# A change to a kernel

A Trainium2 kernel in Tile. Each change is traced through the code before it is run; then its result is given, and at the end why.

## The inputs

From the reference program:

~~~python
D_MODEL = 1024
BATCH = 1
SEQ = 1024
DEPTH = 2
GRID_W = 64
CTX_LEN = 256
NORM_EPS = 1e-6
GLA_HEADS = 4
GLA_DK = 64
GLA_DV = 128
GLA_KW = GLA_HEADS * GLA_DK
GLA_WIDTH = GLA_HEADS * GLA_DV
GLA_GATE_RANK = 16
GLA_TAU = 16.0
GLA_CHUNK = 64
SWA_HEADS = 8
SWA_KV_HEADS = 2
SWA_GROUP = SWA_HEADS // SWA_KV_HEADS
SWA_HD = 64
SWA_WIDTH = SWA_HEADS * SWA_HD
SWA_KVW = SWA_KV_HEADS * SWA_HD
WINDOW = 128
ATT_BLOCK = 128
ROPE_THETA = 10000.0
ROPE_AXIS_DIM = SWA_HD // 2
MIX_WIDTH = GLA_WIDTH + SWA_WIDTH
N_EXPERTS = 16
N_GROUPS = 4
EXPERTS_PER_GROUP = N_EXPERTS // N_GROUPS
TOP_K = 2
D_EXPERT = 512
MOE_BLOCK = 256
IN_SIZES = (GLA_KW, GLA_KW, GLA_WIDTH, GLA_WIDTH, GLA_GATE_RANK, GLA_GATE_RANK, SWA_WIDTH, SWA_KVW, SWA_KVW)
IN_COLS = sum(IN_SIZES)
kernel_name = 'hybrid_gla_swa_moe_dit_block'
_drawn_inputs = setup_inputs
def setup_inputs(seed: int = 0) -> dict:
    key = jax.random.key(seed)
    ks = jax.random.split(key, 24)
    f32 = jnp.float32
    D = D_MODEL
    def nrm(k, shape, s):
        return jax.random.normal(k, shape, f32) * s
    return {
        'x': nrm(ks[0], (BATCH, SEQ, D), 1.0),
        'c': nrm(ks[1], (BATCH, D), 1.0),
        'ctx': nrm(ks[2], (BATCH, CTX_LEN, D), 1.0),
        'c_ctx': nrm(ks[3], (D,), 1.0),
        'w_ada': nrm(ks[4], (DEPTH, D, 6 * D), 0.5 * D ** -0.5),
        'b_ada': nrm(ks[5], (DEPTH, 6 * D), 0.02),
        'norm1': 1.0 + nrm(ks[6], (DEPTH, D), 0.02),
        'norm2': 1.0 + nrm(ks[7], (DEPTH, D), 0.02),
        'w_in': nrm(ks[8], (DEPTH, D, IN_COLS), D ** -0.5),
        'gla_up_f': nrm(ks[9], (DEPTH, GLA_GATE_RANK, GLA_KW), GLA_GATE_RANK ** -0.5),
        'gla_bias_f': nrm(ks[10], (DEPTH, GLA_KW), 0.1),
        'gla_up_b': nrm(ks[11], (DEPTH, GLA_GATE_RANK, GLA_KW), GLA_GATE_RANK ** -0.5),
        'gla_bias_b': nrm(ks[12], (DEPTH, GLA_KW), 0.1),
        'gla_norm': 1.0 + nrm(ks[13], (DEPTH, GLA_WIDTH), 0.02),
        'swa_sink': nrm(ks[14], (DEPTH, SWA_HEADS), 1.0),
        'w_out': nrm(ks[15], (DEPTH, MIX_WIDTH, D), MIX_WIDTH ** -0.5),
        'w_router': nrm(ks[16], (D, N_EXPERTS), D ** -0.5),
        'b_router': nrm(ks[17], (N_EXPERTS,), 0.01),
        'w_gate': nrm(ks[18], (DEPTH, N_EXPERTS, D, D_EXPERT), D ** -0.5),
        'w_up': nrm(ks[19], (DEPTH, N_EXPERTS, D, D_EXPERT), D ** -0.5),
        'w_down': nrm(ks[20], (DEPTH, N_EXPERTS, D_EXPERT, D), D_EXPERT ** -0.5),
        'final_norm': 1.0 + nrm(ks[21], (D,), 0.02),
    }
def setup_inputs(seed=0):
    import zlib
    import numpy as np
    out = dict(_drawn_inputs(seed))
    spreads = {}
    factors = {'gla_norm': 3.634, 'swa_sink': 8.0, 'final_norm': 2.749}
    for name, (base, spread) in spreads.items():
        noise = np.random.default_rng([zlib.crc32(name.encode()), seed]).standard_normal(out[name].shape)
        drawn = base * np.exp(spread * noise) if base else spread * noise
        out[name] = jnp.asarray(drawn.astype(out[name].dtype))
    for name, factor in factors.items():
        out[name] = (out[name] * factor).astype(out[name].dtype)
    return out
~~~

## The kernel

This version passes the check below. Parts that the changes do not touch are left out, as marked.

~~~python
from contextlib import ExitStack
import numpy as np
import concourse.bacc as bacc
import concourse.bass as bass
import concourse.tile as tile
from concourse import mybir
from concourse.bass import ds
from concourse.bass_utils import run_bass_kernel_spmd
from concourse.masks import make_identity
F32 = mybir.dt.float32
F16 = mybir.dt.float16
BF16 = mybir.dt.bfloat16
I32 = mybir.dt.int32
AF = mybir.ActivationFunctionType
OP = mybir.AluOpType
AX = mybir.AxisListType
PSUM = bass.MemoryType.PSUM
DRAM = bass.MemoryType.DRAM
D = 1024
SEQ = 1024
CTX = 256
TOK = SEQ + CTX
DEPTH = 2
NLAT = 8
NT = 10
KD = 8
EPS = 1e-6
HEADS = 4
DK = 64
DV = 128
CHUNK = 64
TAU = 16.0
NCH = TOK // CHUNK
SH = 8
HD = 64
NE = 16
FF = 512
CAP = TOK
NVAR = (128, 160, 192, 224, 256)
C_GQ, C_GK, C_GV, C_GG, C_Z, C_SQ, C_SK = 0, 256, 512, 1024, 1536, 1568, 2080
W_UP = 1024.0
A_UP = 32.0
DOWN = 2.0 ** -15
P_UP = 4096.0
NEG = -1e30
def rope_tables():
    n = np.arange(SEQ)
    row = (n // 64).astype(np.float32)
    col = (n % 64).astype(np.float32)
    inv = np.float32(10000.0) ** (-(np.arange(16, dtype=np.float32) * np.float32(2.0) / np.float32(32)))
    ar = row[:, None] * inv[None, :]
    ac = col[:, None] * inv[None, :]
    s = np.float32(A_UP * DOWN)
    cos = np.concatenate([np.cos(ar), np.cos(ar), np.cos(ac), np.cos(ac)], 1) * s
    sin = np.concatenate([-np.sin(ar), np.sin(ar), -np.sin(ac), np.sin(ac)], 1) * s
    t = np.stack([cos, sin], 1).astype(np.float32)
    return np.ascontiguousarray(t.reshape(NLAT, 128, 2, 64).transpose(1, 0, 2, 3))
def body(tc, x, c, ctx, c_ctx, w_ada, b_ada, norm1, norm2, w_in, gla_up_f, gla_bias_f, gla_up_b,
# ... lines 59 to 61 left out
    PE, V, S, G = nc.tensor, nc.vector, nc.scalar, nc.gpsimd
# ... lines 63 to 66 left out
    def bcast(ap, n, parts=128):
        return bass.AP(tensor=ap.tensor, offset=ap.offset, ap=[[0, parts], [1, n]])
    root = ExitStack()
    pool = lambda name, bufs=1, **k: tc.tile_pool(name=name, bufs=bufs, reuse_waits="tile", **k)
    K = root.enter_context(pool("const"))
    dr = root.enter_context(pool("dram", space=DRAM))
    small = root.enter_context(pool("small", 3))
    gx = root.enter_context(pool("gx", 2))
    cur = {"phase": ""}
    def psum(st, **tags):
        for tag, (banks, bufs) in tags.items():
            cur["ps_" + tag] = st.enter_context(pool(f"ps_{tag}_{cur['phase']}", bufs, space=PSUM)), banks
    def ps_tile(tag):
        p, banks = cur["ps_" + tag]
        return p.tile([128, 512 * banks], F32, name="ps_" + tag)
    def tp_tile():
        return cur["ps_tp"][0].tile([128, 8, 128], F16, name="ps_tp")
    idh = K.tile([128, 128], F16, name="idh")
    make_identity(nc, idh)
    idf = K.tile([128, 128], F32, name="idf")
    make_identity(nc, idf)
    idb = K.tile([128, 128], BF16, name="idb")
    make_identity(nc, idb)
    def selmask(name, dt, base_val, fill, pattern, cm, base=0):
        t = K.tile([128, 128], dt, name=name)
        G.memset(t, base_val)
        G.affine_select(t, t, pattern=pattern, compare_op=OP.is_ge, fill=fill, base=base, channel_multiplier=cm)
        return t
# ... lines 95 to 97 left out
    ones = K.tile([128, 128], F16, name="ones")
    G.memset(ones, 1.0)
    mhalf = K.tile([128, 16], F32, name="mhalf")
    G.memset(mhalf, -0.5)
    posd = K.tile([128, 4], F32, name="posd")
    for j in range(4):
        G.memset(posd[:, j:j + 1], 4.0 - j)
    ebase = K.tile([128, NE], F32, name="ebase")
    G.iota(ebase, pattern=[[CAP, NE]], base=0, channel_multiplier=0, allow_small_or_imprecise_dtypes=True)
    x1dr = [dr.tile([TOK + 128, D], F32, name=f"x1dr{i}") for i in range(DEPTH)]
    h2dr = dr.tile([TOK, 2 * D], F16, name="h2dr")
    idxdr = [dr.tile([NE * CAP, 16], I32, name=f"idxdr{i}") for i in range(DEPTH)]
    moddr = dr.tile([DEPTH * 12, D], F32, name="moddr")
    qdr = dr.tile([NT, 128, 2, 512], F16, name="qdr")
    kdr = dr.tile([NT, 128, 4, 128], F16, name="kdr")
    vdr = dr.tile([NT, 128, 2, 128], F16, name="vdr")
    gdr = dr.tile([2, NT, 128, 256], F32, name="gdr")
    mixdr = dr.tile([NT, 2, 128, 4, 128], F16, name="mixdr")
# ... lines 116 to 119 left out
    crow = K0.tile([16, 128], F32, name="crow")
    dma(crow[0:8], c.rearrange("o (k p) -> (o k) p", p=128))
    dma(crow[8:16], c_ctx.rearrange("(k p) -> k p", p=128))
    cact = K0.tile([16, 128], F32, name="cact")
# ... lines 124 to 126 left out
    cT = K.tile([128, KD, 32], F32, name="cT")
# ... lines 128 to 130 left out
    def raw_tile():
        cur["n"] = (cur.get("n", 0) + 1) % len(cur["raw"])
        return cur["raw"][cur["n"]].tile([128, 2048], F32, name="raw")
    def ada_load(i, j, k, src=None):
        r = src.tile([128, 2048], F32, name="raw", bufs=1) if src else raw_tile()
        dma(r, w_ada[i, k * 128:(k + 1) * 128, j * 2048:(j + 1) * 2048])
        return r
    def ada_mm(ps, k, r, start, stop, pin=lambda q: q):
        for g in range(4):
            pin(PE.matmul(ps[32 * g:32 * g + 32], cT[:, k, :], r[:, g * 512:(g + 1) * 512], start=start, stop=stop,
                          tile_position=(0, 32 * g)))
    def ada_end(i, j, m, acc, tmp):
        rows = lambda t, q0=0, n=4: t[32 * q0:32 * q0 + 32 * n]
        bb = tmp()
        dma(bb, bass.AP(tensor=b_ada.tensor, offset=b_ada[i, j * 2048:].offset, ap=[[512, 4], [0, 32], [1, 512]]))
        V.tensor_add(m, acc, bb)
        if j != 1:
            nb = tmp()
            nrm = norm1 if j == 0 else norm2
            q0 = 2 if j == 0 else 0
            dma(rows(nb, q0, 2), bass.AP(tensor=nrm.tensor, offset=nrm[i].offset, ap=[[512, 2], [0, 32], [1, 512]]))
            V.scalar_tensor_tensor(rows(m, q0, 2), rows(m, q0, 2), 1.0, rows(nb, q0, 2), op0=OP.add, op1=OP.mult)
        for v in range(2):
            r0 = 12 * i + 6 * v + 2 * j
            dma(moddr[r0:r0 + 2].rearrange("q (h c) -> (q h) c", h=2), m.rearrange("(g v) c -> v g c", v=32)[v])
    def ada_steps(i, js, ap, ps_fn, n, pin=lambda q: q, src=None, tmp=None):
        tmp = tmp or (lambda: ap.tile([128, 512], F32, name="adab"))
        todo = [(j, k) for j in js for k in range(0, KD, n)]
        nxt = lambda: [ada_load(i, todo[0][0], todo[0][1] + u, src) for u in range(n)] if todo else None
        r = nxt()
        yield
        while todo:
            j, k = todo.pop(0)
            ps = ps_fn()
            for u in range(n):
                ada_mm(ps, k + u, r[u], u == 0, u == n - 1, pin)
            r = nxt()
            if k == 0:
                m = ap.tile([128, 512], F32, name="adam")
                V.tensor_copy(m, ps)
            else:
                V.tensor_add(m, m, ps)
            if k + n == KD:
                ada_end(i, j, m, m, tmp)
            yield
    def expert_loads(i, raws):
        def load(n, top=NE - 1):
            e, c_ = divmod(n, 6)
            if e > top:
                return
            r = raws[n % 4]
            if c_ < 4:
                src = (w_gate, w_up)[c_ % 2][i, e, 512 * (c_ // 2):512 * (c_ // 2) + 512]
                dma(r.rearrange("p (k c) -> p k c", k=4), src.rearrange("(k p) c -> p k c", p=128))
            else:
                dma(r.rearrange("p (k c) -> p k c", k=2),
                    w_down[i, e, 256 * (c_ - 4):256 * (c_ - 4) + 256].rearrange("(k p) c -> p k c", p=128))
        return load
    def load_mod(i, v, q):
        t = cur["mod"].tile([128, D], F32, name="mod")
        dma(t, bcast(moddr[12 * i + 6 * v + q], D))
        return t
    def rms_scale(ss, n, up, eps=EPS):
        k = ss.shape[1]
        v = small.tile([128, 16], F32, name="rs_v")
        V.tensor_scalar(v[:, :k], ss, 1.0 / (n * up * up), eps / (up * up), op0=OP.mult, op1=OP.add)
        r = small.tile([128, 16], F32, name="rs_r")
        G.tensor_tensor(r[:, :k], v[:, :k], mhalf[:, :k], OP.pow)
        return r[:, :k]
    def modnorm(p, xt, A, B, nb):
        h = p.tile([128, D], F32, name="lnh", bufs=nb)
        ss = small.tile([128, 1], F32, name="ln_ss")
        S.activation(h, xt, AF.Square, accum_out=ss)
        r = rms_scale(ss, D, A_UP)
        t = p.tile([128, D], F32, name="lnt", bufs=nb)
        V.scalar_tensor_tensor(t, xt, r, A, op0=OP.mult, op1=OP.mult)
        V.scalar_tensor_tensor(h, B, A_UP, t, op0=OP.mult, op1=OP.add)
        return h
    def transpose8(dst, src, eng):
        ps = tp_tile()
        for k in range(8):
            PE.transpose(ps[:, k], src[:, k * 128:(k + 1) * 128], idh)
        if eng is S:
            S.copy(dst, ps)
        else:
            V.tensor_copy(dst, ps)
    def split(hi, lo, raw, scale, pin=lambda q: q):
        pin(S.mul(hi, raw, scale))
        pin(V.scalar_tensor_tensor(lo, raw, scale, hi, op0=OP.mult, op1=OP.subtract))
    def load_w(pool_, i, cols, name="w"):
        n = sum(b - a for a, b in cols)
        wh = pool_.tile([128, KD, n], F16, name=name + "h")
        wl = pool_.tile([128, KD, n], F16, name=name + "l")
        r = raw_tile()
        rv = r[:, 0:KD * n].rearrange("p (k c) -> p k c", k=KD)
        o = 0
        for a, b in cols:
            dma(rv[:, :, o:o + b - a], w_in[i, :, a:b].rearrange("(k p) c -> p k c", p=128))
            o += b - a
        split(wh, wl, rv, W_UP)
        return wh, wl
    NPASS = ((0, 0), (0, 1), (1, 0))
    def attention(i, last, xs_tile):
        lat = list(range(NLAT))
        cx = [8, 9]
        qtiles = lat if last else lat + cx
        cur["phase"] = f"att{i}"
        st = ExitStack()
        st2 = ExitStack()
        psum(st, mm=(1, 2), tp=(1, 1), pz=(1, 1), pq=(2, 1), su=(2, 1))
        hp = st2.enter_context(pool(f"hT{i}", side="right"))
        hT = hp.tile([128, 2, KD, TOK], F16, name="hT")
        zT = hp.tile([96, TOK], F16, name="zT")
        wp = st2.enter_context(pool(f"w{i}", 3, side="right"))
        cur["raw"] = [gx]
        tp32_tile = lambda: cur["ps_tp"][0].tile([128, 4, 128], F32, name="ps_tp")
        def proj_tok(ps, t, w, c0, n):
            for a, (sh, sw) in enumerate([(p, k) for k in range(KD) for p in NPASS]):
                PE.matmul(ps, hT[:, sh[0], sw, t * 128:(t + 1) * 128], w[sh[1]][:, sw, c0:c0 + n],
                          start=a == 0, stop=a == 23)
        def proj_tr(ps, w, c0, n, t0, nt):
            for a, (sh, sw) in enumerate([(p, k) for k in range(KD) for p in NPASS]):
                PE.matmul(ps, w[sh[1]][:, sw, c0:c0 + n], hT[:, sh[0], sw, t0:t0 + nt],
                          start=a == 0, stop=a == 23)
        def proj_pairs(w, tiles):
            for t in tiles:
                ps = ps_tile("mm")
                for u in range(2):
                    proj_tok(ps[:, u * 256:(u + 1) * 256], t + u, w, 0, 256)
                yield t, ps
                step()
        pairs = [8, 0, 2, 4, 6]
        qpairs = [t for t in pairs if t in qtiles]
        groups = [(1024, 256, 0), (0, 512, 4), (512, 512, 12)]
        step = lambda: None
        with pool(f"mod{i}", 4) as mp, pool(f"ln{i}", 3) as lp, pool(f"gz{i}", 2) as gz:
            cur["mod"] = mp
            modA = [load_mod(i, v, 1) for v in range(2)]
            modB = [load_mod(i, v, 0) for v in range(2)]
            for n, t in enumerate(cx + lat):
                xt = xs_tile(t, lp)
                v = 1 if t in cx else 0
                h = modnorm(lp, xt, modA[v], modB[v], 3)
                ps = ps_tile(("pq", "su")[n % 2]).rearrange("p (k c) -> p k c", k=KD)
                for k in range(KD):
                    PE.transpose(ps[:, k], h[:, k * 128:(k + 1) * 128], idf)
                hs = hT[:, :, :, t * 128:(t + 1) * 128]
                S.copy(hs[:, 0], ps)
                V.tensor_sub(hs[:, 1], ps, hs[:, 0])
            wgz = [gz.tile([128, KD, 288], F16, name=f"wgz{hl}", bufs=1) for hl in range(2)]
# ... lines 281 to 284 left out
            def gate_out(p, t, gg):
                dma(gdr[p, t:t + 2].rearrange("u p c -> p u c"), gg)
            for t in pairs:
                c0 = 0 if t in qtiles else 256
                gg = gz.tile([128, 2, 256], F32, name="gg")
                pt = tp_tile()
                for u in range(2):
# ... lines 292 to 296 left out
                    z3 = gz.tile([128, 3, 32], F16, name="z3")
# ... lines 298 to 304 left out
            for t, ps in proj_pairs(w, qpairs):
                gg = gz.tile([128, 2, 256], F32, name="gg")
# ... lines 307 to 311 left out
        gmask = gk.tile([128, 2, 128], F32, name="gmask")
# ... lines 313 to 319 left out
        scanm = gk.tile([128, 512], F32, name="scanm")
        G.memset(scanm, 1.0)
        G.memset(scanm.rearrange("p (a b) -> p a b", b=CHUNK)[:, :, 0:1], 0.0)
        wup_raw = gt.tile([128, 512], F32, name="ga")[0:32].rearrange("p (a c) -> p a c", a=2)
# ... lines 324 to 326 left out
        wup = gk.tile([96, 2, 256], F16, name="wup")
# ... lines 328 to 330 left out
        gbias = gk.tile([128, 2, 2], F32, name="gbias")
# ... lines 332 to 334 left out
        def decay(p, t0, n, c0, d, dec):
# ... lines 336 to 338 left out
            a = gt.tile([128, 512], F32, name="ga")[:, :n]
            S.activation(a, pz[:, :n], AF.Abs, bias=bias)
            m = gt.tile([128, 512], F32, name="gm")[:, :n]
# ... lines 342 to 345 left out
            b = gt.tile([128, 512], F32, name="gb", bufs=2)[:, :n]
# ... lines 347 to 352 left out
            ep = gt.tile([128, 512], F32, name="gep", bufs=3)[:, :n]
# ... lines 354 to 357 left out
        def gla_local(p):
            w = load_w(wp, i, [(C_GQ + 128 * p, C_GQ + 128 * p + 128), (C_GK + 128 * p, C_GK + 128 * p + 128)])
            wv = load_w(wp, i, [(C_GV + 256 * p, C_GV + 256 * p + 256)])
            v32 = gk.tile([128, NT, 256], F32, name="v32")
            qin = gk.tile([128, 2, TOK], F32, name="qin")
            A = gk.tile([128, NT, 2, 128], F32, name="A")
            St = [gk.tile([128, NCH + 1, 128], F32, name=f"S{d}") for d in range(2)]
            dec = gk.tile([128, 2, NCH], F32, name="dec")
            D_ = [[decay(p, t0, n, c0, d, dec) for d in range(2)] for t0, n, c0 in groups[:1]]
            for gi, (t0, n, c0) in enumerate(groups):
# ... lines 368 to 387 left out
                for d in range(2):
# ... lines 389 to 392 left out
                    koT = gt.tile([128, 512], F32, name="koT", bufs=2)
# ... lines 394 to 405 left out
                if full:
                    for u in range(0, n // 128, 2):
# ... lines 408 to 416 left out
                        am = gt.tile([128, 4, 2, 128], F32, name="am", bufs=1)
# ... lines 418 to 423 left out
            F, B = St
# ... lines 425 to 430 left out
        def gla_out(p, loc):
            v32, qin, A, F, B = loc
            gnorm = gk.tile([128, 256], F32, name="gnorm")
            dma(gnorm, bcast(gla_norm[i, 256 * p:256 * p + 256], 256))
            for tl in ([8, 9], [0, 1], [2, 3], [4, 5], [6, 7]):
                if tl[0] not in qtiles:
                    continue
                gn = gs.tile([128, 2, 256], F32, name="gn", bufs=1)
# ... lines 439 to 457 left out
                sq = gt.tile([128, 2, 2, 128], F32, name="gb", bufs=2)
                S.activation(sq, pov[:, :, 0:2], AF.Square)
                ss = small.tile([128, 4], F32, name="oss")
                V.reduce_sum(ss.rearrange("p (h t) -> p h t", h=2), sq, axis=AX.X)
                rr = rms_scale(ss, DV, 1.0)
                og = gs.tile([128, 2, 256], F32, name="og", bufs=1)
# ... lines 464 to 473 left out
                gT = gs.tile([128, 2, 4, 128], F16, name="qt")
# ... lines 475 to 478 left out
        def rope_op(dst, tmp, ps, t, nh):
            cs = rtab[:, t, 0][:, None].to_broadcast([128, nh, 64])
            sn = rtab[:, t, 1].rearrange("p (a s d) -> p a s d", a=2, s=2)[:, None].to_broadcast([128, nh, 2, 2, 16])
            V.tensor_tensor(dst.rearrange("p (h d) -> p h d", h=nh), ps.rearrange("p (h d) -> p h d", h=nh), cs, OP.mult)
            V.tensor_tensor(tmp.rearrange("p (h a s d) -> p h a s d", h=nh, a=2, s=2),
                            ps.rearrange("p (h a s d) -> p h a s d", h=nh, a=2, s=2)[:, :, :, ::-1, :], sn, OP.mult)
            V.tensor_add(dst, dst, tmp)
        def swa_kv():
            w = load_w(wp, i, [(C_SK, C_SK + 256)])
            for t, ps in proj_pairs(w, pairs):
                pv = ps.rearrange("p (u c) -> p u c", u=2)
                vs = gs.tile([128, 2, 2, 128], F16, name="vs", bufs=1)
# ... lines 491 to 495 left out
                kd = gs.tile([128, 2, 2, 2, 2, 64], F16, name="qd", bufs=1)
                for u in range(2):
                    k32 = gs.tile([128, 256], F32, name="q32")[:, 0:128]
                    if t < NLAT:
                        k2 = gs.tile([128, 256], F32, name="q2", bufs=1)[:, 0:128]
# ... lines 501 to 510 left out
                qt = gs.tile([128, 8, 128], F16, name="qt")
# ... lines 512 to 514 left out
        def swa_q(g):
            w = load_w(wp, i, [(C_SQ + 256 * g, C_SQ + 256 * g + 256)])
            for t, ps in proj_pairs(w, qpairs):
                qd = gs.tile([128, 2, 4, 2, 64], F16, name="qd", bufs=1)
                for u in range(2):
                    q32 = gs.tile([128, 256], F32, name="q32")
                    if t < NLAT:
                        q2 = gs.tile([128, 256], F32, name="q2", bufs=1)
# ... lines 523 to 532 left out
                qt = gs.tile([128, 8, 128], F16, name="qt")
# ... lines 534 to 536 left out
        if i == 0:
            adp = st.enter_context(pool(f"ada{i}"))
            ada = ada_steps(0, (1, 2), adp, lambda: ps_tile("pz"), 1, tc.keep_in_program_order, adp,
                            lambda: gt.tile([128, 512], F32, name="ga"))
# ... lines 541 to 552 left out
    def mix_and_route(i, last, x_src, qtiles, rm, lay):
        T = len(qtiles)
# ... lines 555 to 559 left out
        kT = kv.tile([128, 2, 2, TOK], F16, name="kT")
        vsw = kv.tile([128, 2, NT, 128], F16, name="vsw")
        wop = st.enter_context(pool(f"wo{i}"))
        wo = [wop.tile([128, KD, D], F16, name=f"wo{hl}") for hl in range(2)]
# ... lines 564 to 576 left out
        sk8 = wop.tile([128, 2, SH], F32, name="sk8")
# ... lines 578 to 582 left out
        order = ([8, 9] if not last else []) + list(range(NLAT))
        for v in ((1, 0) if not last else (0,)):
            mods[v] = [load_mod(i, v, q) for q in (2, 4, 3)]
        Sg = rm.tile([128, NT, NE], F32, name="Sg")
        sp = st.enter_context(pool(f"sp{i}", 2))
        xp = st.enter_context(pool(f"xp{i}", 2))
        qscale = HD ** -0.5 / (A_UP * A_UP)
        TS = {}
        def start(t):
            qt = sp.tile([128, 2, 4, 128], F16, name="qt")
            dma(qt.rearrange("p a b c -> p a (b c)"), qdr[t])
            blocks = [8, 9] + ([] if t >= 8 else [u for u in (t - 1, t, t + 1) if 0 <= u < NLAT])
            nb = len(blocks)
            runs = []
            for b, u in enumerate(blocks):
                if runs and b % 4 and runs[-1][1] + runs[-1][2] == u * 128:
                    runs[-1][2] += 128
                else:
                    runs.append([b * 128, u * 128, 128])
            xt = xp.tile([128, D], F32, name="xt")
            dma(xt, x_src(t))
            mg = xp.tile([128, 2, 2, 2, 128], F16, name="mg")
            for p in range(2):
                dma(mg[:, p], mixdr[t, p].rearrange("p (a b) c -> p a b c", a=2))
            TS[t] = dict(qt=qt, blocks=blocks, nb=nb, runs=runs, P={}, xt=xt, mg=mg)
        def scores(t, j):
            z = TS[t]
            ps = [ps_tile("sc") for _ in range(2)]
            for g in range(2):
                ql = z["qt"][:, g, j]
                for o0, k0, n in z["runs"]:
                    ml = [(o0 + a - k0, mask_l if a < t * 128 else mask_r) for a in ((t - 1) * 128, (t + 1) * 128)
                          if k0 <= a < k0 + n and k0 < SEQ and t < NLAT]
                    PE.matmul(ps[g][:, o0:o0 + n], ql, kT[:, 0, g, k0:k0 + n], start=True, stop=False,
                              skip_group_check=True)
                    PE.matmul(ps[g][:, o0:o0 + n], ql, kT[:, 1, g, k0:k0 + n], start=False, stop=not ml,
                              skip_group_check=True)
                    for a, (mo, mk) in enumerate(ml):
                        PE.matmul(ps[g][:, mo:mo + 128], idb, mk, start=False, stop=a == len(ml) - 1,
                                  skip_group_check=True)
            z["ps"] = ps
        def softmax(t, j):
            z = TS[t]
            w = z["nb"] * 128
            ps = z["ps"]
            rmx = small.tile([128, 2], F32, name="rmx")
            for g in range(2):
                V.reduce_max(rmx[:, g:g + 1], ps[g][:, :w], axis=AX.X)
            nm = small.tile([128, 2], F32, name="nm")
            V.scalar_tensor_tensor(nm, rmx, -qscale, skv[:, 1, j], op0=OP.mult, op1=OP.min)
            l = small.tile([128, 2], F32, name="l")
            P = sp.tile([128, 1280], F32, name="P", bufs=3)[:, :2 * w]
            for g in range(2):
                S.activation(P[:, g * w:g * w + w], ps[g][:, :w], AF.Exp, bias=nm[:, g:g + 1], scale=qscale, accum_out=l[:, g:g + 1])
            es = small.tile([128, 2], F32, name="es")
            V.tensor_add(es, nm, skv[:, 0, j])
            S.activation(es, es, AF.Exp)
            V.tensor_add(l, l, es)
            V.tensor_scalar(l, l, 1.0 / P_UP, None, op0=OP.mult)
            V.reciprocal(l, l)
            for g in range(2):
                S.mul(P[:, g * w:g * w + w], P[:, g * w:g * w + w], l[:, g:g + 1])
            z["P"][j] = P
        def trans(t, j, part):
            z = TS[t]
            P = z["P"][j]
            n2 = 2 * z["nb"]
            if j == 0 and part == 0:
                z["PT"] = sp.tile([128, 10, 2, 4, 128], F16, name="PT", bufs=1)
            for b0 in (range(0, min(8, n2), 4) if part == 0 else range(8, n2, 4)):
                n = min(4, n2 - b0)
                tp = ps_tile("tp")
                for b in range(n):
                    PE.transpose(tp[:, 128 * b:128 * b + 128], P[:, (b0 + b) * 128:(b0 + b + 1) * 128], idf)
                v = tp[:, :128 * n].rearrange("p (b c) -> p b c", c=128)
                S.copy(z["PT"][:, b0:b0 + n, 0, j], v)
                V.tensor_sub(z["PT"][:, b0:b0 + n, 1, j], v, z["PT"][:, b0:b0 + n, 0, j])
        def pv(t):
            z = TS[t]
            po = ps_tile("po")
            seq = [(b, p) for b in range(z["nb"]) for p in NPASS]
            for a, (b, p) in enumerate(seq):
                for g in range(2):
                    PE.matmul(po[64 * g:64 * g + 64], vsw[:, p[1], z["blocks"][b], 64 * g:64 * g + 64],
                              z["PT"][:, g * z["nb"] + b, p[0]].rearrange("p j c -> p (j c)"),
                              start=a == 0, stop=a == len(seq) - 1, skip_group_check=True)
            mx = sp.tile([128, 2, 512], F16, name="mx")
            S.mul(mx[:, 0], po, 1.0 / P_UP)
            V.scalar_tensor_tensor(mx[:, 1], po, 1.0 / P_UP, mx[:, 0], op0=OP.mult, op1=OP.subtract)
            z["mx"] = mx
        def wout(t, half, part):
            z = TS[t]
            if part[0] == 0:
                z["wo"] = ps_tile("wo")
            hs = slice(half * 512, half * 512 + 512)
            for n in range(*part):
                kc, p = n // 3, NPASS[n % 3]
                if kc < 4:
                    l_ = z["mg"][:, kc // 2, p[0], kc % 2]
                else:
                    l_ = z["mx"][:, p[0], (kc - 4) * 128:(kc - 3) * 128]
                PE.matmul(z["wo"], l_, wo[p[1]][:, kc, hs], start=n == 0, stop=n == 23)
            if part[1] == 24:
                g1 = mods[1 if t >= 8 else 0][0]
                tm = xp.tile([128, 512], F32, name="tm", bufs=1)
                V.scalar_tensor_tensor(tm, z["wo"], DOWN, g1[:, hs], op0=OP.mult, op1=OP.mult)
                V.tensor_add(z["xt"][:, hs], z["xt"][:, hs], tm)
        def norm2_rows(t):
            z = TS[t]
            _, A2, B2 = mods[1 if t >= 8 else 0]
            dma(x1dr[i][t * 128:(t + 1) * 128], z["xt"])
            hp = xp.tile([128, 2, D], F16, name="hp", bufs=1)
            h = modnorm(xp, z["xt"], A2, B2, 1)
            S.copy(hp[:, 0], h)
            V.tensor_sub(hp[:, 1], h, hp[:, 0])
            dma(h2dr[t * 128:(t + 1) * 128], hp.rearrange("p a b -> p (a b)"))
            z["hp"] = hp
        def router(t):
            hp = TS.pop(t)["hp"]
            h2T = xp.tile([128, 2, KD, 128], F16, name="h2T", bufs=1)
            for hl in range(2):
                ps = cur["ps_tp"][0].tile([128, 8, 128], F16, name="ps_tp")
                for k in range(8):
                    PE.transpose(ps[:, k], hp[:, hl, k * 128:(k + 1) * 128], idh)
                if hl:
                    V.tensor_copy(h2T[:, hl], ps)
                else:
                    S.copy(h2T[:, hl], ps)
            pr = ps_tile("po")
            n = 0
            for k in range(KD):
                for p in NPASS:
                    PE.matmul(pr[:, 0:NE], h2T[:, p[0], k], wr[:, p[1], k], start=n == 0, stop=n == 23)
                    n += 1
            S.mul(Sg[:, t], pr[:, 0:NE], DOWN)
        R = rm.tile([128, NT + 1, NE], F16, name="R")
        V.memset(R[:, 0], 0.0)
        pos_of = {t: a for a, t in enumerate(order)}
        dest = rm.tile([128, NT, 2], I32, name="dest")
        wts = rm.tile([128, NT, 2], F32, name="wts")
        rp = st.enter_context(pool(f"rp{i}", 1))
        scat = []
        def route(tl):
            n = len(tl)
            t0 = tl[0]
            s = Sg[:, t0:t0 + n]
            S.activation(s, s, AF.Exp, scale=-1.0)
            V.tensor_scalar(s, s, 1.0, None, op0=OP.add)
            V.reciprocal(s, s)
            def tt(nm_, k=NE, dt=F32):
                return rp.tile([128, 4, k], dt, name=nm_)[:, :n]
            g4 = lambda a: a.rearrange("p n (g e) -> p (n g) e", g=4)
            bc4 = lambda a: a.rearrange("p n g -> p (n g)")[:, :, None].to_broadcast([128, 4 * n, 4])
            pb = posd[:, None].to_broadcast([128, 4 * n, 4])
            sb = tt("sb")
            V.tensor_tensor(sb, s, brt[:, None].to_broadcast([128, n, NE]), OP.add)
            def first_max(src, nm_):
                m = tt("m" + nm_, 4)
                V.reduce_max(m, src.rearrange("p n (g e) -> p n g e", g=4), axis=AX.X)
                o = tt("o" + nm_)
                V.tensor_tensor(g4(o), g4(src), bc4(m), OP.is_equal)
                V.tensor_tensor(g4(o), g4(o), pb, OP.mult)
                km = tt("k" + nm_, 4)
                V.reduce_max(km, o.rearrange("p n (g e) -> p n g e", g=4), axis=AX.X)
                V.tensor_tensor(g4(o), g4(o), bc4(km), OP.is_equal)
                return m, o
            m1, o1 = first_max(sb, "1")
            sb2 = tt("sb2")
            V.scalar_tensor_tensor(sb2, o1, NEG, sb, op0=OP.mult, op1=OP.add)
            m2, o2 = first_max(sb2, "2")
            gs_ = tt("gs", 4)
            V.tensor_add(gs_, m1, m2)
            gm_ = tt("gm", 1)
            V.reduce_max(gm_[:, :, 0], gs_, axis=AX.X)
            gq = tt("gq", 4)
            V.tensor_tensor(gq, gs_, gm_.to_broadcast([128, n, 4]), OP.is_equal)
            V.tensor_tensor(gq, gq, posd[:, None].to_broadcast([128, n, 4]), OP.mult)
            V.reduce_max(gm_[:, :, 0], gq, axis=AX.X)
            V.tensor_tensor(gq, gq, gm_.to_broadcast([128, n, 4]), OP.is_equal)
            V.tensor_tensor(g4(o1), g4(o1), bc4(gq), OP.mult)
            V.tensor_tensor(g4(o2), g4(o2), bc4(gq), OP.mult)
            M = tt("M", NE, F16)
            V.tensor_add(M, o1, o2)
            a0 = pos_of[t0]
            for u in range(n):
                V.tensor_add(R[:, a0 + u + 1], R[:, a0 + u], M[:, u])
            yield
            pk = ps_tile("po")
            pkv = pk[:, 0:n * NE]
            PE.matmul(pkv, tri, M.rearrange("p n e -> p (n e)"), start=True, stop=False)
            PE.matmul(pkv, ones, R[:, a0:a0 + n].rearrange("p n e -> p (n e)"), start=False, stop=True)
            dd = tt("dd")
            V.tensor_tensor(dd, pkv.rearrange("p (n e) -> p n e", n=n), ebase[:, None].to_broadcast([128, n, NE]), OP.add)
            sw = tt("sw", 2)
            df = tt("df", 2)
# ... lines 778 to 782 left out
                V.tensor_tensor(tmp2, o, dd, OP.mult)
                V.reduce_sum(df[:, :, kk], tmp2, axis=AX.X)
            V.tensor_copy(dest[:, t0:t0 + n], df)
            tot = tt("tot", 1)
            V.tensor_add(tot[:, :, 0], sw[:, :, 0], sw[:, :, 1])
            V.reciprocal(tot, tot)
            V.tensor_tensor(wts[:, t0:t0 + n], sw, tot.to_broadcast([128, n, 2]), OP.mult)
            for u in range(n):
                t = t0 + u
                tk = rp.tile([128, 2, 16], I32, name="tk", bufs=3)
# ... lines 793 to 795 left out
                for kk in range(2):
                    q = G.indirect_dma_start(out=idxdr[i][:], out_offset=bass.IndirectOffsetOnAxis(
                        ap=dest[:, t, kk:kk + 1], axis=0), in_=tk[:, kk], in_offset=None)
                    for o_ in scat:
                        tc.declare_no_dep(q.ins, o_.ins, reason="rows of distinct slots")
                    scat.append(q)
        batches = ([[8, 9]] if not last else []) + [[0, 1, 2], [3, 4, 5, 6], [7]]
        pend = []
        def routed(t):
            router(t)
            if t == batches[0][-1]:
                pend.append(route(batches.pop(0)))
                next(pend[-1])
        def route_end():
            while pend:
                next(pend.pop(0), None)
        ada = iter(())
        if i == 0:
            adp = st.enter_context(pool(f"adad{i}"))
            ada = ada_steps(1, (0, 1, 2), adp, lambda: ps_tile("po"), 2)
        step = lambda: next(ada, None)
        slots = [(t, j) for t in order for j in range(4)]
        def slot(n, fa=(), fb=()):
            if n < len(slots):
                scores(*slots[n])
            if 0 <= n - 2 < len(slots):
                trans(*slots[n - 2], 0)
            if n < len(slots):
                softmax(*slots[n])
            for f in fa:
                f()
            if 0 <= n - 2 < len(slots):
                trans(*slots[n - 2], 1)
            for f in fb:
                f()
        with tc.manual_schedule(engines={mybir.EngineType.PE}):
            start(order[0])
            for a in range(T + 1):
                u = order[a - 1] if a else None
                v = order[a - 2] if a > 1 else None
                slot(4 * a, [lambda: (wout(v, 1, (0, 24)), norm2_rows(v))] if v is not None else [])
                if a + 1 < T:
                    start(order[a + 1])
                if a == T:
                    for _ in ada:
                        pass
                    raws = [gx.tile([128, 2048], F32, name="raw") for _ in range(2)]
                    raws += [ex.tile([128, 2048], F32, name="raw") for _ in range(2)]
                    load = expert_loads(i, raws)
                    for c_ in range(4):
                        load(c_)
                slot(4 * a + 1, [lambda: wout(u, 0, (0, 12))] if u is not None else [], [step])
                slot(4 * a + 2, [lambda: pv(u)] if u is not None else [], [route_end])
                slot(4 * a + 3, [lambda: wout(u, 0, (12, 24))] if u is not None else [],
                     ([lambda: routed(v)] if v is not None else []) + ([step] if a % 3 == 1 else []))
            wout(order[-1], 1, (0, 24))
            norm2_rows(order[-1])
            routed(order[-1])
            route_end()
        pc = ps_tile("po")
        PE.matmul(pc[:, 0:NE], ones, R[:, T], start=True, stop=True)
        cnt = rm.tile([128, NE], I32, name="cnt")
        V.tensor_copy(cnt, pc[:, 0:NE])
        top = rm.tile([1, 1], I32, name="top")
        V.reduce_max(top, pc[0:1, 0:NE], axis=AX.X)
        var = rm.tile([1, NE], I32, name="var")
        vt = rp.tile([1, 2, NE], F32, name="vt")
# ... lines 863 to 867 left out
        st.close()
        return cnt, var, top, raws, load
    def moe(i, last, cnt, var, top, raws, load):
        cur["phase"] = f"moe{i}"
        st = ExitStack()
        psum(st, gu=(1, 2), tp=(1, 2), y=(1, 4))
# ... lines 874 to 877 left out
        if last:
            g2 = ex.tile([128, D], F32, name="g2", bufs=1)
            dma(g2, bcast(moddr[12 * i + 5], D))
        def w_tiles():
            return [[wp.tile([128, n, c_], F16, name=f"{nm}{hl}") for hl in range(2)]
                    for nm, n, c_ in (("wg", KD, FF), ("wu", KD, FF), ("wd", 4, D))]
        def weights(e, w, c_, top=NE - 1, pin=lambda q: q):
            r = raws[(6 * e + c_) % 4]
            if c_ < 4:
                dst, q, k = w[c_ % 2], c_ // 2, 4
            else:
                dst, q, k = w[2], c_ - 4, 2
            split(dst[0][:, k * q:k * q + k], dst[1][:, k * q:k * q + k], r.rearrange("p (k c) -> p k c", k=k), W_UP,
                  pin)
            load(6 * e + c_ + 4, top)
        def fetch(row, b):
            ix = bp.tile([128, 16], I32, name=f"ix{b}", bufs=4)
            dma(ix, idxdr[i][row])
            xg = bp.tile([128, 2 * D], F16, name=f"xg{b}", bufs=3)
            G.indirect_dma_start(out=xg, out_offset=None, in_=h2dr[:],
                                 in_offset=bass.IndirectOffsetOnAxis(ap=ix[:, 0:1], axis=0))
            return ix, xg
        def gates(ix, b):
            if last:
                return g2
            g = ex.tile([128, D], F32, name=f"g{b}", bufs=1)
            G.indirect_dma_start(out=g, out_offset=None, in_=moddr[:],
                                 in_offset=bass.IndirectOffsetOnAxis(ap=ix[:, 3:4], axis=0))
            return g
        def to_xT(xT, xgs, parts=range(4)):
            for b, (_, xg) in enumerate(xgs):
                for hl in range(2):
                    if 2 * b + hl in parts:
                        transpose8(xT[:, hl, :, b * 128:(b + 1) * 128], xg[:, hl * D:(hl + 1) * D], (S, V)[hl])
        def compute(w, xT, ixs, N, fill=()):
            fill = list(fill)
            def more():
                if fill:
                    fill.pop(0)()
            wg, wu, wd = w
            hT = bp.tile([128, 2, 4, 256], F16, name="hT")
            for m in range(4):
                gu = ps_tile("gu").rearrange("p (a n) -> p a n", a=2)
                ms = slice(128 * m, 128 * m + 128)
                for a, ww in enumerate((wg, wu)):
# ... lines 923 to 928 left out
                sg = bp.tile([128, 256], F32, name="sg")
                S.activation(sg[:, 0:N], gu[:, 0, 0:N], AF.Silu, scale=DOWN)
                h32 = bp.tile([128, 256], F32, name="h32")
# ... lines 932 to 935 left out
            for b in range((N + 127) // 128):
                M = min(128, N - 128 * b)
# ... lines 938 to 949 left out
                ws = bp.tile([128, 1], F32, name="ws")
                V.tensor_scalar(ws, ix.bitcast(F32)[:, 2:3], DOWN, None, op0=OP.mult)
                y = bp.tile([128, D], F32, name="y")
# ... lines 953 to 961 left out
        TPS = ((), (0,), (1,), (2, 3), (), ())
        def fetch2(e):
            return [fetch(slice(e * CAP + 128 * b, e * CAP + 128 * b + 128), b) for b in range(2)]
        def xT_tile():
            return bp.tile([128, 2, KD, 256], F16, name="xT")
# ... lines 967 to 972 left out
        for e in range(NE):
# ... lines 974 to 981 left out
            for v in tc.Switch(ve, n=len(NVAR)):
                fill = []
                if nxt:
                    def step(c_, parts):
                        def go():
                            weights(e + 1, w_n, c_, pin=tc.keep_in_program_order)
                            to_xT(xT_n, xq[e + 1], parts)
                        return go
# ... lines 990 to 1007 left out
    with pool("rawa", 4) as rp_, pool("ada") as ap:
        cur["raw"] = [rp_]
        ps = ps_tile("mm")
        for k in range(KD):
            ada_mm(ps, k, ada_load(0, 0, k), k == 0, k == KD - 1)
        ada_end(0, 0, ap.tile([128, 512], F32, name="adam"), ps, lambda: ap.tile([128, 512], F32, name="adab", bufs=2))
    rtab = K.tile([128, NLAT, 2, 64], F32, name="rtab")
    dma(rtab, rope)
    wr_raw = K0.tile([128, KD, NE], F32, name="wr_raw")
    dma(wr_raw, w_router.rearrange("(k p) e -> p k e", p=128))
    wr = K.tile([128, 2, KD, NE], F16, name="wr")
    S.mul(wr[:, 0], wr_raw, W_UP)
    V.scalar_tensor_tensor(wr[:, 1], wr_raw, W_UP, wr[:, 0], op0=OP.mult, op1=OP.subtract)
    brt = K.tile([128, NE], F32, name="brt")
    dma(brt, bcast(b_router, NE))
    per = NE * CAP // 128
    zi = K0.tile([128, per, 16], I32, name="zi")
    zr = K0.tile([128, per], I32, name="zr")
    G.memset(zi, 0)
    G.iota(zr, pattern=[[1, per]], base=0, channel_multiplier=per)
    V.tensor_single_scalar(zr, zr, 127, op=OP.bitwise_and)
    V.tensor_scalar(zi[:, :, 1], zr, TOK, None, op0=OP.add)
    z0 = K0.tile([128, D], F32, name="z0")
# ... lines 1031 to 1035 left out
    for i in range(DEPTH):
# ... lines 1037 to 1040 left out
            def x_src(t):
                return x[t * 128:(t + 1) * 128] if t < 8 else ctx[0, (t - 8) * 128:(t - 7) * 128]
        else:
            def x_src(t):
                return x1dr[0][t * 128:(t + 1) * 128]
        def xs_tile(t, lp):
            xt = lp.tile([128, D], F32, name="xt")
            dma(xt, x_src(t))
            return xt
# ... lines 1050 to 1053 left out
    with pool("fin", 3) as fp:
        fn = fp.tile([128, D], F32, name="fn", bufs=1)
        dma(fn, bcast(final_norm, D))
        for t in range(NLAT):
            xt = fp.tile([128, D], F32, name="xt")
            dma(xt, x1dr[1][t * 128:(t + 1) * 128])
            o = fp.tile([128, D], F32, name="fo")
            ss = small.tile([128, 1], F32, name="ln_ss")
# ... lines 1062 to 1066 left out
NAMES = ("x", "c", "ctx", "c_ctx", "w_ada", "b_ada", "norm1", "norm2", "w_in", "gla_up_f", "gla_bias_f", "gla_up_b",
         "gla_bias_b", "gla_norm", "swa_sink", "w_out", "w_router", "b_router", "w_gate", "w_up", "w_down",
         "final_norm")
def kernel(**inputs):
    arrays = {n: np.ascontiguousarray(np.asarray(inputs[n])) for n in NAMES}
    arrays["rope"] = rope_tables()
    nc = bacc.Bacc("TRN2", target_bir_lowering=False, num_devices=1)
    args = [nc.dram_tensor("in_" + n, a.shape, mybir.dt.from_np(a.dtype), kind="ExternalInput").ap()
            for n, a in arrays.items()]
    o = nc.dram_tensor("out_0_dram", (1, SEQ, D), F32, kind="ExternalOutput").ap()
    with tile.TileContext(nc) as tc:
        body(tc, *args, o)
    r = run_bass_kernel_spmd(nc, [{"in_" + n: a for n, a in arrays.items()}], core_ids=[0])
    return np.asarray(r.results[0]["out_0_dram"])
~~~

## The check

Each version is built for the chip and then run in the instruction-level simulator with its race detector on. The run must end, and the outputs must be finite and agree with the reference within bounds. A version can fail by a data race, a semaphore race, a deadlock, NaN or inf, wrong values, a read of memory that it has not written, or a refusal by the build. The simulator fills memory that was never written with NaN and refuses most reads of bytes that still belong to an earlier tile. Tile gives a tile its slot at its first write; tiles of one tag take their slots in the order in which the code first writes them, while other ready work may be reordered; a deadlock over slots is found when the kernel is built.

## Change 1, to the kernel above

~~~diff
--- before.py
+++ after.py
@@ -657,15 +657,21 @@
                 v = tp[:, :128 * n].rearrange("p (b c) -> p b c", c=128)
                 S.copy(z["PT"][:, b0:b0 + n, 0, j], v)
                 V.tensor_sub(z["PT"][:, b0:b0 + n, 1, j], v, z["PT"][:, b0:b0 + n, 0, j])
-        def pv(t):
+        def pv(t, part):
             z = TS[t]
-            po = ps_tile("po")
+            if part == 0:
+                z["po"] = ps_tile("po")
+            po = z["po"]
             seq = [(b, p) for b in range(z["nb"]) for p in NPASS]
+            cut = len(seq) // 2
             for a, (b, p) in enumerate(seq):
-                for g in range(2):
-                    PE.matmul(po[64 * g:64 * g + 64], vsw[:, p[1], z["blocks"][b], 64 * g:64 * g + 64],
-                              z["PT"][:, g * z["nb"] + b, p[0]].rearrange("p j c -> p (j c)"),
-                              start=a == 0, stop=a == len(seq) - 1, skip_group_check=True)
+                if (a >= cut) == part:
+                    for g in range(2):
+                        PE.matmul(po[64 * g:64 * g + 64], vsw[:, p[1], z["blocks"][b], 64 * g:64 * g + 64],
+                                  z["PT"][:, g * z["nb"] + b, p[0]].rearrange("p j c -> p (j c)"),
+                                  start=a == 0, stop=a == len(seq) - 1, skip_group_check=True)
+            if part == 0:
+                return
             mx = sp.tile([128, 2, 512], F16, name="mx")
             S.mul(mx[:, 0], po, 1.0 / P_UP)
             V.scalar_tensor_tensor(mx[:, 1], po, 1.0 / P_UP, mx[:, 0], op0=OP.mult, op1=OP.subtract)
@@ -697,17 +703,19 @@
             V.tensor_sub(hp[:, 1], h, hp[:, 0])
             dma(h2dr[t * 128:(t + 1) * 128], hp.rearrange("p a b -> p (a b)"))
             z["hp"] = hp
+        def h2_part(t, hl):
+            z = TS[t]
+            if hl == 0:
+                z["h2T"] = xp.tile([128, 2, KD, 128], F16, name="h2T", bufs=1)
+            ps = cur["ps_tp"][0].tile([128, 8, 128], F16, name="ps_tp")
+            for k in range(8):
+                PE.transpose(ps[:, k], z["hp"][:, hl, k * 128:(k + 1) * 128], idh)
+            if hl:
+                V.tensor_copy(z["h2T"][:, hl], ps)
+            else:
+                S.copy(z["h2T"][:, hl], ps)
         def router(t):
-            hp = TS.pop(t)["hp"]
-            h2T = xp.tile([128, 2, KD, 128], F16, name="h2T", bufs=1)
-            for hl in range(2):
-                ps = cur["ps_tp"][0].tile([128, 8, 128], F16, name="ps_tp")
-                for k in range(8):
-                    PE.transpose(ps[:, k], hp[:, hl, k * 128:(k + 1) * 128], idh)
-                if hl:
-                    V.tensor_copy(h2T[:, hl], ps)
-                else:
-                    S.copy(h2T[:, hl], ps)
+            h2T = TS.pop(t)["h2T"]
             pr = ps_tile("po")
             n = 0
             for k in range(KD):
@@ -726,6 +734,7 @@
             n = len(tl)
             t0 = tl[0]
             s = Sg[:, t0:t0 + n]
+            yield 0
             S.activation(s, s, AF.Exp, scale=-1.0)
             V.tensor_scalar(s, s, 1.0, None, op0=OP.add)
             V.reciprocal(s, s)
@@ -746,10 +755,13 @@
                 V.reduce_max(km, o.rearrange("p n (g e) -> p n g e", g=4), axis=AX.X)
                 V.tensor_tensor(g4(o), g4(o), bc4(km), OP.is_equal)
                 return m, o
+            yield 0
             m1, o1 = first_max(sb, "1")
+            yield 0
             sb2 = tt("sb2")
             V.scalar_tensor_tensor(sb2, o1, NEG, sb, op0=OP.mult, op1=OP.add)
             m2, o2 = first_max(sb2, "2")
+            yield 0
             gs_ = tt("gs", 4)
             V.tensor_add(gs_, m1, m2)
             gm_ = tt("gm", 1)
@@ -759,6 +771,7 @@
             V.tensor_tensor(gq, gq, posd[:, None].to_broadcast([128, n, 4]), OP.mult)
             V.reduce_max(gm_[:, :, 0], gq, axis=AX.X)
             V.tensor_tensor(gq, gq, gm_.to_broadcast([128, n, 4]), OP.is_equal)
+            yield 0
             V.tensor_tensor(g4(o1), g4(o1), bc4(gq), OP.mult)
             V.tensor_tensor(g4(o2), g4(o2), bc4(gq), OP.mult)
             M = tt("M", NE, F16)
@@ -766,7 +779,7 @@
             a0 = pos_of[t0]
             for u in range(n):
                 V.tensor_add(R[:, a0 + u + 1], R[:, a0 + u], M[:, u])
-            yield
+            yield 0
             pk = ps_tile("po")
             pkv = pk[:, 0:n * NE]
             PE.matmul(pkv, tri, M.rearrange("p n e -> p (n e)"), start=True, stop=False)
@@ -783,6 +796,7 @@
                 V.tensor_tensor(tmp2, o, dd, OP.mult)
                 V.reduce_sum(df[:, :, kk], tmp2, axis=AX.X)
             V.tensor_copy(dest[:, t0:t0 + n], df)
+            yield 0
             tot = tt("tot", 1)
             V.tensor_add(tot[:, :, 0], sw[:, :, 0], sw[:, :, 1])
             V.reciprocal(tot, tot)
@@ -805,35 +819,41 @@
             router(t)
             if t == batches[0][-1]:
                 pend.append(route(batches.pop(0)))
-                next(pend[-1])
-        def route_end():
-            while pend:
-                next(pend.pop(0), None)
+        def route_step(n=1):
+            for _ in range(n):
+                while pend and next(pend[0], 1):
+                    pend.pop(0)
         ada = iter(())
         if i == 0:
             adp = st.enter_context(pool(f"adad{i}"))
             ada = ada_steps(1, (0, 1, 2), adp, lambda: ps_tile("po"), 2)
         step = lambda: next(ada, None)
         slots = [(t, j) for t in order for j in range(4)]
-        def slot(n, fa=(), fb=()):
+        def slot(n, pre=(), fa=(), fb=()):
+            live = 0 <= n - 2 < len(slots)
             if n < len(slots):
                 scores(*slots[n])
-            if 0 <= n - 2 < len(slots):
+            for f in pre:
+                f()
+            if live:
                 trans(*slots[n - 2], 0)
             if n < len(slots):
                 softmax(*slots[n])
             for f in fa:
                 f()
-            if 0 <= n - 2 < len(slots):
+            if live:
                 trans(*slots[n - 2], 1)
             for f in fb:
                 f()
+            route_step()
         with tc.manual_schedule(engines={mybir.EngineType.PE}):
             start(order[0])
             for a in range(T + 1):
                 u = order[a - 1] if a else None
                 v = order[a - 2] if a > 1 else None
-                slot(4 * a, [lambda: (wout(v, 1, (0, 24)), norm2_rows(v))] if v is not None else [])
+                w = order[a - 3] if a > 2 else None
+                on = lambda t, *fs: fs if t is not None else ()
+                slot(4 * a, on(w, lambda: routed(w)), on(v, lambda: wout(v, 1, (0, 24)), lambda: norm2_rows(v)))
                 if a + 1 < T:
                     start(order[a + 1])
                 if a == T:
@@ -844,14 +864,20 @@
                     load = expert_loads(i, raws)
                     for c_ in range(4):
                         load(c_)
-                slot(4 * a + 1, [lambda: wout(u, 0, (0, 12))] if u is not None else [], [step])
-                slot(4 * a + 2, [lambda: pv(u)] if u is not None else [], [route_end])
-                slot(4 * a + 3, [lambda: wout(u, 0, (12, 24))] if u is not None else [],
-                     ([lambda: routed(v)] if v is not None else []) + ([step] if a % 3 == 1 else []))
-            wout(order[-1], 1, (0, 24))
-            norm2_rows(order[-1])
-            routed(order[-1])
-            route_end()
+                slot(4 * a + 1, (), on(u, lambda: wout(u, 0, (0, 12))), [step])
+                slot(4 * a + 2, (), on(u, lambda: pv(u, 0)), on(u, lambda: pv(u, 1)))
+                slot(4 * a + 3, (), on(u, lambda: wout(u, 0, (12, 18))) + on(v, lambda: h2_part(v, 0)),
+                     on(u, lambda: wout(u, 0, (18, 24))) + on(v, lambda: h2_part(v, 1))
+                     + ((step,) if a % 3 == 1 else ()))
+            u, v = order[-1], order[-2]
+            routed(v)
+            wout(u, 1, (0, 24))
+            norm2_rows(u)
+            route_step(9)
+            h2_part(u, 0)
+            h2_part(u, 1)
+            routed(u)
+            route_step(9)
         pc = ps_tile("po")
         PE.matmul(pc[:, 0:NE], ones, R[:, T], start=True, stop=True)
         cnt = rm.tile([128, NE], I32, name="cnt")
~~~

### Trace

1. The hunks, in order.
- `pv(t, part)`: one `po` tile is kept in `z["po"]`. `seq` is cut in half, and `mx` is made only in part 1.
- `h2_part`: the router's transposes move out. They touch `ps_tp`, `z["h2T"]` (xp, bufs=1) and `z["hp"]`.
- `router`: pops TS and reads `h2T`; it takes a `po` tile.
- `route`: extra `yield 0` points, touching the rp tags and Sg, R, dest.
- `route_step` replaces `route_end`.
- `slot` gains `pre` and ends with `route_step()`.
- Main loop: `routed` moves to three tiles behind. `pv(u, 0)` sits in `fa` and `pv(u, 1)` in `fb`. `wout` is cut at 18. The tail is rewritten.

2. `pv` arithmetic. For t=0, blocks are [8, 9, 0, 1], so nb=4, seq has 12 entries and cut=6. `(a >= cut) == part` compares a bool with 0 or 1, so part 0 takes a=0..5 and part 1 takes a=6..11. `start` falls at a=0 and `stop` at a=11. For nb=2, seq has 6 entries and cut=3. For nb=5 it has 15 and cut=7. Every matmul is issued once. The two g groups write partitions 0-63 and 64-127 of one bank. Those are different quadrants, and the Trainium skill's PSUM page keeps the zero region per bank and quadrant, so the two starts do not clear each other.

3. Does anything else claim `po` between the halves? In slot 4a+2, `fa` runs `pv(u, 0)`, then `trans(..., 1)` writes `ps_tp`, then `fb` runs `pv(u, 1)`. The slot's `route_step()` comes after `fb`, and `step` is not in this slot. No `po` tile is asked for while the sum is open.

4. What does `trans(..., 1)` need when it stands between the halves? PE is under `tc.manual_schedule(engines={mybir.EngineType.PE})`, so its instructions keep code order. In slot n=4a+2, `slots[n-2]` is `slots[4a]` = (order[a], 0). That is j == 0, part 0, which runs `z["PT"] = sp.tile([128, 10, 2, 4, 128], F16, name="PT", bufs=1)`. The tag has one slot. Its first write is `S.copy(z["PT"][:, b0:b0 + n, 0, j], v)`, and it must wait until the previous PT, that of u=order[a-1], has its last reader done. Those readers are the matmuls in `pv(u, ...)`.

5. The same place before the change. Part 0 puts transposes into up to two `ps_tp` tiles (b0=0 and 4). Their copies wait for PT. PE goes on to the whole of `pv(u)`, which needs no `ps_tp` tile. Old PT is released, the copies run, and part 1's transposes find a free `ps_tp` slot. Two tp slots are enough there.

6. The changed order on PE for slot 4a+2 is: scores, part 0 transposes, first half of `pv(u)`, part 1 transposes, second half of `pv(u)`. First trips by hand, for layer 0 with order = 8, 9, 0, 1, ...:
- a=1: order[1]=9, nb=2, n2=4. Part 0 has b0=0 only. Part 1 is `range(8, 4, 4)`, empty.
- a=2: order[2]=0, nb=4, n2=8. Part 0 has b0=0 and 4. Part 1 is `range(8, 8, 4)`, empty. The second half of pv(9) follows without a new tp tile, so PT is released.
- a=3: order[3]=1, blocks [8, 9, 0, 1, 2], nb=5, n2=10. Part 0 has b0=0 and 4, two tiles. Part 1 has b0=8, n=2, a third `ps_tp` tile.

7. How many tp slots can exist? The `psum(...)` line of this phase is left out, so the count is bounded from the printed lines. The chip has 8 banks of 2 KiB. An `sc` tile is read over w = 5*128 = 640 fp32, 2560 bytes, so it spans 2 banks. `scores` makes two. `nm` needs `reduce_max` of both before either `AF.Exp` reads its tile, so both are live together: 4 banks. `po` holds the open pv sum and takes at least 1 bank. `wo` is another pool, at least 1. That leaves at most 2 banks for `tp`, whose tile is one bank. So tp has at most two slots.

8. Slot n=14 (a=3, u=0) with two tp slots.
- The transposes for b0=0 and 4 fill tp slots A and B.
- Slot A is released only after its `S.copy` and `V.tensor_sub`. Both work in the new PT of tile 1, and so does everything that drains B.
- The new PT waits for the last reader of tile 0's PT. That reader is in `pv(0, 1)`, matmuls a=6..11.
- On PE, `pv(0, 1)` stands behind the transposes for b0=8.
- Those transposes need a third tp tile, so they wait for slot A.

The chain closes on itself: b0=8 transpose → slot A → copy → new PT → `pv(0, 1)` → behind the b0=8 transpose in PE order.

9. Can reordering break the loop? ACT and DVE work may be reordered, but `S.copy` needs the PT slot in any order. PE order is fixed by the manual schedule. PT has bufs=1, and the tile of t=0 is read by part 1 of pv in all of its second-half blocks. No schedule escapes. In layer 1 (`last`), order starts 0, 1, and a=1 has u=0 and n2=10, so the same cycle would stand there.

10. The other places, briefly.
- `wout(u, 0, (12, 18))` does not allocate, since `part[0]` is 12. (18, 24) finishes with `stop` at 23.
- `h2_part(v, 0)` in slot 4a+3 reads `z["hp"]`, written by `norm2_rows(v)` in slot 4a. The next `hp` (bufs=1) is written in slot 4a+4, after both halves are read.
- `h2T` is written in slot 4a+3 and read by `routed(w)` at slot 4(a+1), where w is the old v. The next `h2T` comes three slots later.
- `route_step`: `yield 0` stops the while, and exhaustion returns 1 and pops. Batches run one after another, so R is chained in order and the rp tags do not interleave.
- The tail pops order[-2], then order[-1]. `route_step(9)` exceeds the seven yields plus the finish, so everything drains before `R[:, T]` is read.
- The middle of `route` is partly left out.

11. Weighing: the arithmetic, the router split and the generators hold. The cycle of step 8 is certain on every schedule, because it rests on the one PT slot, at most two tp slots and fixed PE order. The forecast is a deadlock over slots, found when the kernel is built, at the first tile with five blocks.

Verdict before the run: it deadlocks (chance of passing: 4 in 100).

### Result

The version deadlocked.

~~~text
DeadlockException: Deadlock detected!
Tile tk_7701 (needed by I-7702, InstIota from kernel.py::807) is waiting for a slot of tag 'tk' (without tag= or offset=, a tile's tag is its name) of pool 'rp0' (bufs=3); all of that tag's slots are held by tk_6418, tk_6428, tk_7691.
Tile qt_5684 (needed by I-5685, InstDMACopy from kernel.py::593) is waiting for a slot of tag 'qt' (without tag= or offset=, a tile's tag is its name) of pool 'sp0' (bufs=2); all of that tag's slots are held by qt_4970, qt_5297.
Tile mg_5301 (needed by I-5302, InstDMACopy from kernel.py::606) is waiting for a slot of tag 'mg' (without tag= or offset=, a tile's tag is its name) of pool 'xp0' (bufs=2); all of that tag's slots are held by mg_4724, mg_4974.
Tile xt_5299 (needed by I-5300, InstDMACopy from kernel.py::603) is waiting for a slot of tag 'xt' (without tag= or offset=, a tile's tag is its name) of pool 'xp0' (bufs=2); all of that tag's slots are held by xt_4722, xt_4972.
Tile PT_5406 (needed by I-5412, InstTensorCopy from kernel.py::658) is waiting for a slot of tag 'PT' (without tag= or offset=, a tile's tag is its name) of pool 'sp0' (bufs=1); all of that tag's slots are held by PT_5052.
Tile ps_tp_5451 (needed by I-5452, InstMatmult from kernel.py::656) is waiting for a slot of tag 'ps_tp' (without tag= or offset=, a tile's tag is its name) of pool 'ps_tp_mix0' (bufs=2); all of that tag's slots are held by ps_tp_5407, ps_tp_5414.
Tile raw_5974 (needed by I-5975, InstDMACopy from kernel.py::136) is waiting for a slot of tag 'raw' (without tag= or offset=, a tile's tag is its name) of pool 'rawe0' (bufs=2); all of that tag's slots are held by raw_5375, raw_5767.
Tile raw_5976 (needed by I-5977, InstDMACopy from kernel.py::136) is waiting for a slot of tag 'raw' (without tag= or offset=, a tile's tag is its name) of pool 'gx' (bufs=2); all of that tag's slots are held by raw_5377, raw_5769.
[cut]
~~~

## Trying a fix

Step 8 found it: `PT_5406` waits for `PT_5052`, and `ps_tp_5451` waits behind `ps_tp_5407` and `ps_tp_5414`, with bufs=2. A repair must put all of `pv(u, 1)` before `trans(..., 1)` on PE; moving both halves one hook earlier keeps the split.

~~~diff
--- before.py
+++ after.py
@@ -866,5 +866,5 @@
                         load(c_)
                 slot(4 * a + 1, (), on(u, lambda: wout(u, 0, (0, 12))), [step])
-                slot(4 * a + 2, (), on(u, lambda: pv(u, 0)), on(u, lambda: pv(u, 1)))
+                slot(4 * a + 2, on(u, lambda: pv(u, 0)), on(u, lambda: pv(u, 1)))
                 slot(4 * a + 3, (), on(u, lambda: wout(u, 0, (12, 18))) + on(v, lambda: h2_part(v, 0)),
                      on(u, lambda: wout(u, 0, (18, 24))) + on(v, lambda: h2_part(v, 1))
~~~

PE now runs scores, `pv(u, 0)`, at most two transpose tiles, `pv(u, 1)`, then the third tile. The second half needs no `ps_tp` slot, so the old `PT` is released and the copies drain. The old `PT` is complete since slot 4a+1. The `po` sum stays open only across part 0, which takes no `po`. No tile is added. The remaining risk is a fault in the router split or its left-out lines, which the deadlock hid. Chance of passing: 88 in 100.

The patched version passed the check.

The run confirms that the patched order builds and agrees with the reference; it was not run on a chip. It cures the fault, since the second half no longer stands behind the third `ps_tp` request. It keeps both halves and gives up the `pv` work around `trans(..., 1)`; they now stand around part 0. The sentence above, "A repair must put all of `pv(u, 1)` before `trans(..., 1)`" is too strict: the single `PT` slot is also a link.

## Why change 1 failed

A wait for a slot can end only if the work that frees the slot does not stand, in a fixed engine order, behind the waiting instruction. Here the cycle rests on `bufs=1` on `PT`, the two `ps_tp` slots in the message and the manual schedule of PE. Before the change, all of `pv(u)` stood in `fa`, before `trans(..., 1)`, so the same single slot was safe.

On a chip. The build stops while the instructions are being ordered, so no program exists and nothing reaches a chip.

The trace in hindsight. Steps 4, 6, 7 and 8 decided it, and they hold. Recounted: slot 14, n2=10, cut=6 of 12, and seven yields in `route`.

Step 7 bounded `tp` at two slots from the bank count, because the `psum(...)` line is left out; the message confirms `bufs=2`. Step 10's remark on `route` rested partly on left-out lines, and the passing run of the patched version supports it. The layer 1 cycle of step 9 was not reached by the failing build; the patched version passed with both layers.

To carry over. When work that frees a tile's slot is split around other work in a fixed engine order, count the slots which that other work asks for before the second half, and check whether freeing them needs the slot that the second half frees.
